# A change to a kernel

A Trainium2 kernel in raw Bass. Each change is traced through the code before it is run; then its result is given, and at the end why.

## The inputs

From the reference program:

~~~python
D_MODEL = 1024
BATCH = 1
SEQ = 1024
DEPTH = 2
CTX_LEN = 256
GRID_W = 64
NORM_EPS = 1e-6
N_MOD = 6
MIX_WIDTH = D_MODEL
SC_WIDTH = MIX_WIDTH // 2
SC_CONV = 3
SC_PAD_LEFT = 1
GLA_HEADS = 4
GLA_VALUE = MIX_WIDTH // 2
GLA_DV = GLA_VALUE // GLA_HEADS
GLA_DK = GLA_DV // 2
GLA_KEY = GLA_HEADS * GLA_DK
GLA_RANK = 16
GLA_TAU = 16.0
GLA_CHUNK = 64
EVEN_SIZES = (SC_WIDTH, SC_WIDTH, SC_WIDTH, GLA_KEY, GLA_VALUE)
EVEN_KV_SIZES = (GLA_KEY, GLA_VALUE, GLA_RANK, GLA_RANK)
EVEN_KV_START = 3 * SC_WIDTH + GLA_KEY + GLA_VALUE
EVEN_IN = EVEN_KV_START + GLA_KEY + GLA_VALUE + 2 * GLA_RANK
EVEN_OUT = SC_WIDTH + GLA_VALUE
LRU_WIDTH = MIX_WIDTH // 2
LRU_HEADS = 4
LRU_HEAD_DIM = LRU_WIDTH // LRU_HEADS
LRU_CONV = 4
LRU_PAD_LEFT = 2
LRU_C = 8.0
SG_WIDTH = MIX_WIDTH // 2
SG_GROUPS = 4
SG_GROUP_DIM = SG_WIDTH // SG_GROUPS
SG_CHUNK = 128
ODD_SIZES = (LRU_WIDTH, LRU_WIDTH, SG_WIDTH, SG_WIDTH)
ODD_IN = 2 * LRU_WIDTH + 2 * SG_WIDTH
N_EXPERTS = 16
~~~

The reference program's inputs, by name, type and shape:

~~~text
x: float32 [1, 1024, 1024]
c: float32 [1, 1024]
ctx: float32 [1, 256, 1024]
c_ctx: float32 [1024]
ada_w: float32 [2, 1024, 6144]
ada_b: float32 [2, 6144]
norm_mix_g: float32 [2, 1024]
norm_ffn_g: float32 [2, 1024]
norm_final_g: float32 [1024]
ev_w_in: float32 [1, 1024, 3104]
ev_conv_w: float32 [1, 3, 512]
ev_conv_b: float32 [1, 512]
ev_decay_up: float32 [1, 2, 16, 256]
ev_decay_b: float32 [1, 2, 256]
ev_norm_g: float32 [1, 512]
ev_w_out: float32 [1, 1024, 1024]
od_w_in: float32 [1, 1024, 2048]
od_conv_w: float32 [1, 4, 512]
od_conv_b: float32 [1, 512]
od_gate_a_w: float32 [1, 2, 4, 128, 128]
od_gate_a_b: float32 [1, 2, 512]
od_gate_x_w: float32 [1, 2, 4, 128, 128]
od_gate_x_b: float32 [1, 2, 512]
od_lambda: float32 [1, 2, 512]
od_sg_norm_g: float32 [1, 512]
od_sg_w: float32 [1, 4, 128, 128]
od_sg_b: float32 [1, 4, 128]
od_w_out: float32 [1, 1024, 1024]
moe_router: float32 [2, 1024, 16]
moe_w_gate: float32 [2, 16, 1024, 1024]
moe_w_up: float32 [2, 16, 1024, 1024]
moe_w_down: float32 [2, 16, 1024, 1024]
~~~

## The kernel

This version passes the check below. Parts that the changes do not touch are left out, as marked.

~~~python
from contextlib import ExitStack
import concourse.bass as bass
from concourse import mybir
F32 = mybir.dt.float32
F32R = mybir.dt.float32r
U32 = mybir.dt.uint32
ALU = mybir.AluOpType
ACT = mybir.ActivationFunctionType
AXX = mybir.AxisListType.X
P = 128
D = 1024
KC = D // P
TL = 8
TC = 2
NT = TL + TC
T = NT * P
LAT = TL * P
# ... lines 18 to 23 left out
NCH = T // CHUNK
# ... lines 25 to 28 left out
NE = 16
# ... lines 30 to 36 left out
VEC = {}
_row = 0
for _name, _n in (("c", 8), ("c_ctx", 8), ("mix_g", 16), ("ffn_g", 16), ("ev_conv_w", 12), ("ev_conv_b", 4),
                  ("decay_b", 4), ("ev_norm_g", 4), ("od_conv_w", 16), ("od_conv_b", 4), ("gate_a_b", 8),
                  ("gate_x_b", 8), ("lam", 8), ("sg_norm_g", 4)):
# ... lines 42 to 48 stand in the diff
            return ctx.enter_context(nc.semaphore(name))
        def sb(name, words, dt=F32):
# ... lines 51 to 57 left out
        vcol = sb("vcol", P)
        adab = sb("adab", 96)
        silc = sb("silc", 16)
        modc = sb("modc", 192)
        scg = sb("scg", 64)
        bc, bc_r = sb_twice("bc", 4 * D)
# ... lines 64 to 73 left out
        dec = sb("dec", 4 * NCH)
        lruc = sb("lruc", 24)
# ... lines 76 to 80 left out
        gcolT = sb("gcolT", 48)
        icolT = sb("icolT", 48, U32)
        gidx = sb("gidx", 4, U32)
        sm = sb("sm", 4 * NE)
        R_H, R_Hr = sb_twice("R_H", KC * T)
        R_C, R_Cr = sb_twice("R_C", KC * T)
        vrow, adab_row = R_C[:, 0:P], R_C[:, P:2 * P]
        R_M, R_Mr = sb_twice("R_M", 15360)
        R_W, R_Wr = sb_twice("R_W", 11264)
        hT = R_H[:, :].rearrange("p (k t) -> p k t", k=KC)
        cat = R_C[:, :].rearrange("p (k t) -> p k t", k=KC)
        vtok = R_M[:, 0:NT * 512].rearrange("p (t n) -> p t n", t=NT)
# ... lines 93 to 99 left out
        XN = R_W[:, 10240:11264]
# ... lines 101 to 106 left out
        XC = R_M[:, 0:5120].rearrange("p (c t) -> p c t", c=4)
        HL = R_M[:, 5120:9216].rearrange("p (c t) -> p c t", c=4)
        vln = R_M[:, 9216:13312].rearrange("p (t n) -> p t n", t=TL)
        sgw = R_M[:, 13312:13824].rearrange("p (g n) -> p g n", g=4)
        sgwT = R_M[:, 13824:14336].rearrange("p (g n) -> p g n", g=4)
        sgb = R_M[:, 14848:15360].rearrange("p (g n) -> p g n", g=4)
        cat1 = R_C[:, 0:8192].rearrange("p (k t) -> p k t", k=KC)
        gatew = R_C[:, 8192:10240].rearrange("p (m j) -> p m j", m=16)
        affT = R_M[:, 14336:15360]
# ... lines 116 to 130 left out
        tkv = R_C[:, 9472:9600]
        tki = R_C[:, 9600:9728].bitcast(U32)
        tmo = R_C[:, 8448:9472]
        sil, hid, eout = XB[0], XB[1], XN
        ps = ctx.enter_context(nc.psum_tensor("ps", [P, 8, BANK], F32))
        def wide(s, n):
            return ps[:, 3 * s:3 * s + 3, :].rearrange("p b n -> p (b n)")[:, 0:n]
        xres = nc.dram_tensor("xres", [T, D], F32).ap()
        xnd = nc.dram_tensor("xnd", [T, D], F32).ap()
# ... lines 140 to 149 left out
        stream = [ada_unit(0, 0, k) for k in range(KC)]
# ... lines 151 to 157 left out
        n_even = len(stream)
# ... lines 159 to 163 left out
        index = {key: i for i, (key, _) in enumerate(stream)}
        n_in_slot = [slot_of[:i + 1].count(slot_of[i]) for i in range(len(stream))]
        before = [max([j for j in range(i) if slot_of[j] == slot_of[i]], default=None) for i in range(len(stream))]
# ... lines 167 to 179 left out
        jobs = even_jobs + odd_jobs
        n_even_jobs = len(even_jobs)
# ... lines 182 to 186 left out
        norm0 = {"mix0": 0, "ffn0": NT, "mix1": 2 * NT, "ffn1": 3 * NT, "final": 3 * NT + TL}
        def sems(names):
            return [sem(n) for n in names.split()]
        s_const, s_zero, s_small = sems("s_const s_zero s_small")
        s_load = [sem(f"s_load{i}") for i in range(WS)]
        s_used, s_vt, s_vc, s_silc = sems("s_used s_vt s_vc s_silc")
        s_adar, s_adat, s_adac, s_scg = sems("s_adar s_adat s_adac s_scg")
        s_diag, s_bcp, s_bc = sems("s_diag s_bcp s_bc")
        s_dv, s_ac, s_po = sems("s_dv s_ac s_po")
        s_xl = sems("s_xl0 s_xl1")
        s_ss, s_sq, s_xn, s_tp, s_hd, s_ha = sems("s_ss s_sq s_xn s_tp s_hd s_ha")
        s_job, s_ja, s_jd, s_vm, s_ve = sems("s_job s_ja s_jd s_vm s_ve")
        s_dx, s_dl, s_eb, s_qk = sems("s_dx s_dl s_eb s_qk")
# ... lines 200 to 206 stand in the diff
        s_gd, s_gdc, s_gi, s_gic, s_si, s_sic = sems("s_gd s_gdc s_gi s_gic s_si s_sic")
        s_tx, s_txd, s_txa, s_sil, s_hid, s_hidc = sems("s_tx s_txd s_txa s_sil s_hid s_hidc")
        s_c1, s_c2, s_c3, s_c4, s_c5, s_c6, s_c7 = sems("s_c1 s_c2 s_c3 s_c4 s_c5 s_c6 s_c7")
        s_th, s_thd, s_tha, s_eo, s_eoc, s_sc, s_scc = sems("s_th s_thd s_tha s_eo s_eoc s_sc s_scc")
        s_gw, s_sgt, s_sgc, s_xc, s_vg, s_vn, s_vs, s_vq = sems("s_gw s_sgt s_sgc s_xc s_vg s_vn s_vs s_vq")
        s_sg, s_lc, s_le, s_lv, s_lq, s_l1, s_l2 = sems("s_sg s_lc s_le s_lv s_lq s_l1 s_l2")
        s_gf, s_fin = sems("s_gf s_fin")
        s_xst, s_nst = sems("s_xst0 s_xst1"), sem("s_nst")
        s_lg, s_mx, s_ex, s_af, s_aft, s_afc = sems("s_lg s_mx s_ex s_af s_aft s_afc")
        s_tk, s_tkt, s_idx, s_rt = sems("s_tk s_tkt s_idx s_rt")
        class Chain:
# ... lines 218 to 223 left out
            def do(self, ins):
                self.eng.wait_ge(self.s, self.mark(ins))
# ... lines 226 to 238 left out
        for n in range(norm0["final"] + TL):
            xl_count[n] = n // 2 + 1
        stored = [n for n in range(norm0["final"] + TL)
# ... lines 242 to 249 stand in the diff
                n_ada += 1
                used_when.append((s_used, n_ada))
            elif key[0] in ("v0", "v1"):
                used_when.append((s_vm, NT))
            elif key[0] in ("w0", "w1"):
                used_when.append((s_vm, NT + TL))
            else:
                kind, half = ("k", 0) if key[0] in "kq" else (key[0][:-1], int(key[0][-1]))
                kind = key[0] if key[0] in "kq" else kind
# ... lines 259 to 264 stand in the diff
            _, l, g, k = stream[i][0]
            if k == 0 and 3 * l + g > 0:
# ... lines 267 to 282 left out
        def norm_transposes(pe, n, bank, last):
            pe.wait_ge(s_xn, n + 1)
            if last is not None:
                pe.wait_ge(s_hd, last + 1)
                pe.wait_ge(s_ha, last + 1)
            for k in range(KC):
                ins = pe.transpose(ps[:, bank + k // 4, (k % 4) * P:(k % 4 + 1) * P], normed(n)[:, k * P:(k + 1) * P],
                                   ident[:, :])
            ins.then_inc(s_tp, 1)
# ... lines 292 to 309 left out
        def v_tile(pe, t, unit):
# ... lines 311 to 316 left out
            ins.then_inc(s_vm, 1)
# ... lines 318 to 328 left out
        def pe_even(pe):
# ... lines 330 to 352 left out
            for t in range(NT):
                if t >= 2:
                    pe.wait_ge(s_ve, t - 1)
                v_tile(pe, t, index[("v0",)])
            for i in range(index[("q",)], n_even):
                key = stream[i][0]
                if key[0] == "ada":
                    if key[1:] == (0, 1, 0):
                        pe.wait_ge(s_ve, NT)
# ... lines 362 to 370 left out
        def pe_gla(pe):
            for p in range(2):
                pe.wait_ge(s_qk, p + 1)
                for g in range(5):
                    n = 5 * p + g
                    if p == 0 and g == 0:
                        pe.wait_ge(s_ja, emptied["act"][n_even_jobs])
                        pe.wait_ge(s_jd, emptied["dve"][n_even_jobs])
# ... lines 379 to 386 left out
                for b in range(NCH // 4):
                    if b >= 2:
                        pe.wait_ge(s_tst, 2 * NCH * p + 8 * (b - 1))
                    for s in range(4 * b, 4 * b + 4):
                        for r in range(2):
                            c = order[r][s]
                            h0, t = 64 * (c % 2), c // 2
                            for hh in range(2):
                                ins = pe.matmul(ps[64 * hh:64 * hh + 64, 2 * (b % 2) + c % 2, (s % 4) * P:(s % 4 + 1) * P],
                                                ktok[h0:h0 + 64, t, r, 64 * hh:64 * hh + 64],
                                                vtok[h0:h0 + 64, t, (2 * p + hh) * P:(2 * p + hh + 1) * P],
                                                start=True, stop=True)
# ... lines 399 to 405 stand in the diff
                    for hh in range(2):
                        for r in range(2):
                            for tt in range(2):
                                t = 2 * g + tt
                                qd = (qT if r == 0 else kT)[64 * hh:64 * hh + 64, p, t * P:(t + 1) * P]
                                ins = pe.matmul(ps[:, 4 + hh, (2 * r + tt) * P:(2 * r + tt + 1) * P],
# ... lines 412 to 420 stand in the diff
                            o = ps[:, 6 + hh, tt * P:(tt + 1) * P]
                            vh = vtok[:, t, (2 * p + hh) * P:(2 * p + hh + 1) * P]
# ... lines 423 to 428 left out
                                        mm.append((o[:, cc * 64:(cc + 1) * 64], SIN[64 * hh:64 * hh + 64, r, c, :], qd))
# ... lines 430 to 439 stand in the diff
                n0 = (0 if l == 0 else 4) + m
# ... lines 441 to 447 left out
        def pe_wout(pe, l):
# ... lines 449 to 455 left out
            if l == 0:
                pe.wait_ge(s_of, 10)
            else:
                pe.wait_ge(s_cat, 1)
                pe.wait_ge(s_sge, TL)
                pe.wait_ge(s_ja, emptied["act"][len(jobs)])
            src = cat if l == 0 else cat1
            for i in range(nt + 3):
                if i < nt:
                    if i >= 2:
                        pe.wait_ge(s_x1, r0 + i - 1)
# ... lines 467 to 470 left out
                    ins.then_inc(s_y, 1)
# ... lines 472 to 527 left out
        def dve_ada(dve, own, a):
# ... lines 529 to 556 left out
        def act_even_job(act, own, j):
            kind, b, n, who = jobs[j]
            act.wait_ge(s_job, j + 1)
            w = wide(j % 2, n)
            if kind == "lr":
                ins = nc.scalar.copy(lrT[0:32, :], w[0:32, :])
            elif kind == "k":
                ins = nc.scalar.copy(kT[:, b, :], w)
            elif kind == "q":
                ins = nc.scalar.mul(qT[:, b, :], w, DK ** -0.5)
            elif kind == "g":
                ins = nc.scalar.activation(cat[:, 4 + b, :], w, ACT.Silu)
            elif kind == "cg":
                if b >= 2:
                    act.wait_ge(s_cv, b - 1)
                ins = nc.scalar.copy(TMP[b % 2], w)
            ins.then_inc(s_ja, 1)
        def act_decay(act, own, pd):
            t = TMP[2 + pd % 2]
            act.wait_ge(s_dx, pd + 1)
            own.do(nc.scalar.activation(t, t, ACT.Exp, scale=-1.0))
            nc.scalar.activation(t, t, ACT.Ln, bias=1.0).then_inc(s_dl, 1)
        def dve_decay_in(dve, pd):
            j = job_at[("dec", pd, False)]
            dve.wait_ge(s_job, j + 1)
            nc.vector.tensor_scalar(BX[:, pd, :], wide(j % 2, T), vcol[:, VEC["decay_b"] + pd:VEC["decay_b"] + pd + 1],
                                    None, ALU.add).then_inc(s_jd, 1)
            dve.wait_ge(s_jd, emptied["dve"][j + 1])
            nc.vector.scalar_tensor_tensor(out=TMP[2 + pd % 2], in0=BX[:, pd, :], scalar=-1.0, in1=BX[:, pd, :],
                                           op0=ALU.mult, op1=ALU.max).then_inc(s_dx, 1)
        def dve_decay_out(dve, own, pd):
            t, x = TMP[2 + pd % 2], BX[:, pd, :]
            dve.wait_ge(s_dl, pd + 1)
            own.do(nc.vector.scalar_tensor_tensor(out=t, in0=x, scalar=0.0, in1=t, op0=ALU.min, op1=ALU.subtract))
            if pd < 2:
                ins = nc.vector.tensor_tensor_scan(x, chunk0[:, :], t, 0.0, ALU.mult, ALU.add)
            else:
                ins = nc.vector.tensor_tensor_scan(BX[:, pd, ::-1], chunk0[:, :], t[:, ::-1], 0.0, ALU.mult, ALU.add)
            ins.then_inc(s_dsc, 1)
        def dve_even_job(dve, own, j):
            kind, b, n, who = jobs[j]
            dve.wait_ge(s_job, j + 1)
            w = wide(j % 2, n)
            if kind == "bg":
                dve.wait_ge(s_cv, b + 1)
                nc.vector.tensor_tensor(cat[:, b, :], cat[:, b, :], w, ALU.mult).then_inc(s_jd, 1)
                return
            p = TMP[b % 2]
            dve.wait_ge(s_ja, emptied["act"][job_at[("cg", b, False)] + 1])
            nc.vector.tensor_tensor(p, p, w, ALU.mult).then_inc(s_jd, 1)
            dve.wait_ge(s_jd, emptied["dve"][j + 1])
            w0 = VEC["ev_conv_w"] + b
            tap = [vcol[:, w0 + 4 * i:w0 + 4 * i + 1] for i in range(3)]
            o = cat[:, b, :]
            own.do(nc.vector.tensor_scalar(o, p, tap[1], vcol[:, VEC["ev_conv_b"] + b:VEC["ev_conv_b"] + b + 1],
                                           ALU.mult, ALU.add))
            for src, dst in (((0, GRID - 1), (1, GRID)), ((1, GRID), (0, GRID - 1))):
                tp = tap[0] if dst[0] == 1 else tap[2]
                p3 = p[:, 0:LAT].rearrange("p (r x) -> p r x", x=GRID)[:, :, src[0]:src[1]]
                o3 = o[:, 0:LAT].rearrange("p (r x) -> p r x", x=GRID)[:, :, dst[0]:dst[1]]
                nc.vector.scalar_tensor_tensor(out=o3, in0=p3, scalar=tp, in1=o3, op0=ALU.mult, op1=ALU.add)
                s0, d0 = (0, 1) if dst[0] == 1 else (1, 0)
# ... lines 619 to 624 stand in the diff
            if p == 0:
                act.wait_ge(s_dsc, 4)
# ... lines 627 to 633 left out
        def dve_decayed(dve, own, p):
            dve.wait_ge(s_eb, p + 1)
            if p == 0:
                dve.wait_ge(s_ja, emptied["act"][n_even_jobs])
# ... lines 638 to 645 left out
        def act_gla(act, own):
            act_exps(act, 0)
            act_exps(act, 1)
            for p in range(2):
                for g in range(5):
                    n = 5 * p + g
                    act.wait_ge(s_kt, n + 1)
                    nc.scalar.copy(ktok[:, 2 * g:2 * g + 2, :, :].rearrange("p t r d -> p (t r d)"),
                                   ps[:, n % 2, :]).then_inc(s_kc, 1)
                for s in range(NCH - 1):
                    n = NCH * p + s
                    for r in range(2):
                        act.wait_ge(s_tst, 2 * n + r + 1)
                        c, c1 = order[r][s], order[r][s + 1]
# ... lines 660 to 666 stand in the diff
                        act.wait_ge(s_qk, 2)
                    if n >= 2:
# ... lines 669 to 679 stand in the diff
            dve.wait_ge(s_job, n_even_jobs)
            own.do(nc.vector.memset(R_H[:, 7680:9728], 0.0))
            for p in range(2):
                for s in range(NCH):
# ... lines 684 to 686 left out
                    for r in range(2):
# ... lines 688 to 694 left out
                        else:
                            i = (2 * r + p) * NCH + order[r][s - 1]
                            dve.wait_ge(s_tst, 2 * (n - 1) + r + 1)
                            ins = nc.vector.scalar_tensor_tensor(out=TST[:, r, s % 2, :], in0=TST[:, r, (s - 1) % 2, :],
# ... lines 699 to 705 stand in the diff
                        dve.wait_ge(s_o, n - 1)
                    for r in range(2):
                        mask = (maskf, maskb)[r].bitcast(U32).unsqueeze(1).broadcast_to([P, 2, P])
                        for hh in range(2):
                            ins = nc.vector.copy_predicated(
# ... lines 711 to 726 stand in the diff
            for m, (_, blk, w) in enumerate(gate_rows(l)):
                for k in range(KC):
# ... lines 729 to 732 left out
                    nc.vector.tensor_scalar(diag[:, (n % 2) * P:(n % 2 + 1) * P], ident[:, :], modc[:, i:i + 1], None,
                                            ALU.mult).then_inc(s_diag, 1)
        def act_gates(act, l):
            for m, (row, _, _) in enumerate(gate_rows(l)):
                n0 = (0 if l == 0 else 4) + m
                act.wait_ge(s_bcp, KC * (n0 + 1))
                nc.scalar.copy(bc[:, row * D:(row + 1) * D], ps[:, 0:2, :].rearrange("p b n -> p (b n)")).then_inc(s_bc, 1)
        def dve_wout(dve, own, l):
# ... lines 741 to 747 left out
            for i in range(nt + 3):
                if i < nt:
                    n = n0 + i
                    dve.wait_ge(s_y, r0 + i + 1)
# ... lines 752 to 755 left out
                    nc.vector.tensor_tensor(XB[n % 2], XB[n % 2], y, ALU.add).then_inc(s_x1, 1)
# ... lines 757 to 783 left out
            nc.vector.tensor_copy(tkf[0:ne, :], tki[0:ne, :]).then_inc(s_tk, 1)
# ... lines 785 to 788 left out
            nc.vector.tensor_copy(gcolT[:, 0:ne], ps[:, 2, 0:ne]).then_inc(s_idx, 1)
        def act_wout(act, own, l):
            nt, n0, r0 = (NT, norm0["ffn0"], 0) if l == 0 else (TL, norm0["ffn1"], NT)
            act_gates(act, l)
            for i in range(nt + 3):
                if 1 <= i <= nt:
                    act_blocks(act, n0 + i - 1, l, 1, i - 1, 0)
                if i < nt:
                    n = n0 + i
                    act.wait_ge(s_x1, r0 + i + 1)
                    if i >= 1:
                        act.wait_ge(s_nst, 16 * (r0 + i))
                    act_square(act, n)
                    act_root(act, n)
                if 2 <= i <= nt + 1:
                    t, b, s0 = i - 2, 16 + 4 * (i % 2), 32 * (i % 2)
                    act.wait_ge(s_mx, r0 + t + 1)
                    if t >= 2:
                        act.wait_ge(s_aft, r0 + t - 1)
                    nc.scalar.activation(sm[:, s0:s0 + NE], ps[:, 2, 0:NE], ACT.Exp, bias=st[:, b + 1:b + 2],
                                         accum_out=st[:, b + 2:b + 3]).then_inc(s_ex, 1)
        def sp_wout(sp, l):
            nt, n0, r0 = (NT, norm0["ffn0"], 0) if l == 0 else (TL, norm0["ffn1"], NT)
            w = (I["ev_w_out"] if l == 0 else I["od_w_out"]).rearrange("l (k p) n -> (l p) k n", p=P)
            if l == 0:
                sp.wait_ge(s_job, n_even_jobs)
# ... lines 815 to 818 left out
                sp.wait_ge(s_of, 10)
            else:
                sp.wait_ge(s_job, len(jobs))
                sp.wait_ge(s_vm, NT + TL)
# ... lines 823 to 826 left out
            for i in range(nt + 1):
# ... lines 828 to 835 left out
                if i >= 1:
                    t, n = i - 1, n0 + i - 1
                    sp.wait_ge(s_x1, r0 + t + 1)
                    sp.dma_start(xres[t * P:(t + 1) * P, :], XB[n % 2]).then_inc(s_xst[n % 2], 16)
                    sp.wait_ge(s_xn, n + 1)
                    sp.dma_start(xnd[t * P:(t + 1) * P, :], XN).then_inc(s_nst, 16)
                if i == 0:
                    sp.dma_start(router[:, :].rearrange("p (k e) -> p k e", e=NE),
                                 I["moe_router"][l].rearrange("(k p) e -> p k e", p=P)).then_inc(s_rt, 16)
        def act_square(act, n):
            if not before_mixer(n):
                act.wait_ge(s_tp, n)
            squares = R_C[:, 3 * D:4 * D] if before_mixer(n) else XN
# ... lines 849 to 877 left out
        def sp_moe(sp, l):
            n0 = NE * l
            w = [I[x].rearrange("l e (j k p) n -> (l e j) p k n", j=4, p=P)
                 for x in ("moe_w_gate", "moe_w_up", "moe_w_down")]
            if l == 0:
                sp.wait_ge(s_o, 10)
            else:
                sp.wait_ge(s_sge, TL)
                sp.wait_ge(s_lru, 8)
            def load(m, e, e2, odd):
                u, slot = first_unit(l, m, e, odd)
                for j in range(4):
                    if isinstance(u, int) and u == 12 * NE * l + 4 and j == 3:
                        sp.wait_ge(s_lg, NT if l == 0 else NT + TL)
                    if not (isinstance(u, int) and u < 12 * NE * l + 8):
                        if l == 0:
                            sp.wait_ge(s_mm, u + j - 7)
                        else:
                            sp.wait_ge(s_lo, u + j - 7)
                    src = w[m][(n0 + e) * 4 + j] if isinstance(e, int) else \
                        w[m][bass.ds((n0 + e) * 4 + j, 1)].rearrange("a p k n -> p (a k) n")
                    sp.dma_start(raw[slot + j].rearrange("p (k n) -> p k n", k=2), src).then_inc(s_el[slot + j], 16)
            def step(e2, odd):
                for m in matrix_order(e2, odd, l):
                    load(*m)
            moe_steps(sp, step)
            load(2, NE - 1, NE // 2 - 1, 1)
        def pe_moe(pe, l):
# ... lines 906 to 996 left out
        def act_moe(act, l):
# ... lines 998 to 1081 left out
        def dve_moe(dve, l):
# ... lines 1083 to 1187 left out
        def pool_moe(pool, l):
            n0 = NE * l
            C = CAPC if l == 0 else 0
            def gather(count, first):
# ... lines 1192 to 1195 left out
                pool.tensor_copy(gidx[:, 0:1], icolT[:, bass.ds(e, 1)]).then_inc(s_gi, 1)
                if C:
                    if not first:
                        pool.wait_ge(s_gdc, n * 16)
                    pool.tensor_copy(gidx[0:C, 1:2], icolT[0:C, bass.ds(e + 32, 1)]).then_inc(s_gic, 1)
                pool.wait_ge(s_idx, l + 1)
                pool.wait_ge(s_gi, count)
                pool.indirect_dma_start(out=xg, out_offset=None, in_=xnd,
                                        in_offset=bass.IndirectOffsetOnAxis(ap=gidx[:, 0:1], axis=0)).then_inc(s_gd, 16)
                if C:
                    pool.wait_ge(s_idx, l + 1)
                    pool.wait_ge(s_gic, count)
                    pool.indirect_dma_start(out=xgc[0:C, :], out_offset=None, in_=xnd,
                                            in_offset=bass.IndirectOffsetOnAxis(ap=gidx[0:C, 1:2], axis=0)).then_inc(s_gdc, 16)
            def scatter(count, first):
                n, e = count - 1, count - 1 - n0
                pool.wait_ge(s_eo, count)
                if not first:
                    pool.wait_ge(s_sc, n * 16)
                    if C:
                        pool.wait_ge(s_scc, n * 16)
                pool.tensor_copy(gidx[:, 2:3], icolT[:, bass.ds(e, 1)]).then_inc(s_si, 1)
                if C:
                    pool.tensor_copy(gidx[0:C, 3:4], icolT[0:C, bass.ds(e + 32, 1)]).then_inc(s_sic, 1)
                pool.wait_ge(s_idx, l + 1)
                pool.wait_ge(s_si, count)
                pool.indirect_dma_start(out=xres, out_offset=bass.IndirectOffsetOnAxis(ap=gidx[:, 2:3], axis=0),
                                        in_=eout, in_offset=None, compute_op=ALU.add).then_inc(s_sc, 16)
                if C:
# ... lines 1225 to 1227 left out
                    pool.indirect_dma_start(out=xres, out_offset=bass.IndirectOffsetOnAxis(ap=gidx[0:C, 3:4], axis=0),
                                            in_=outc[0:C, :], in_offset=None, compute_op=ALU.add).then_inc(s_scc, 16)
# ... lines 1230 to 1244 left out
        def sp_final(sp):
            n0 = norm0["final"]
            sp.wait_ge(s_sc, 16 * 2 * NE)
            sp.wait_ge(s_eo, 2 * NE)
            sp.dma_start(bc[:, 0:D], I["norm_final_g"].partition_broadcast(P)).then_inc(s_gf, 16)
            for t in range(TL + 1):
                n = n0 + t
                if t < TL:
                    if t >= 2:
                        sp.wait_ge(s_xst[n % 2], 16 * xst_count[n - 2])
                    sp.dma_start(XB[n % 2], xres[t * P:(t + 1) * P, :]).then_inc(s_xl[n % 2], 16)
                if t >= 1:
                    m = n - 1
                    sp.wait_ge(s_fin, t)
                    sp.dma_start(out.rearrange("b t d -> (b t) d")[(t - 1) * P:t * P, :], XB[m % 2]).then_inc(s_xst[m % 2], 16)
            for b in range(2):
                sp.wait_ge(s_xst[b], 16 * max(xst_count[n] for n in xst_count if n % 2 == b))
        def act_final(act):
            for t in range(TL):
                n = norm0["final"] + t
                act.wait_ge(s_xl[n % 2], 16 * xl_count[n])
                nc.scalar.activation(XN, XB[n % 2], ACT.Square, accum_out=st[:, 4 * (n % 2):4 * (n % 2) + 1]).then_inc(s_ss, 1)
                act_root(act, n)
        def dve_final(dve, own):
            dve.wait_ge(s_gf, 16)
            for t in range(TL):
                n = norm0["final"] + t
                b = n % 2
                dve.wait_ge(s_sq, n + 1)
                own.do(nc.vector.reciprocal(st[:, 4 * b + 2:4 * b + 3], st[:, 4 * b + 1:4 * b + 2]))
                nc.vector.scalar_tensor_tensor(out=XB[b], in0=XB[b], scalar=st[:, 4 * b + 2:4 * b + 3], in1=bc[:, 0:D],
                                               op0=ALU.mult, op1=ALU.mult).then_inc(s_fin, 1)
        def pe_odd(pe):
            pe.wait_ge(s_gw, 64)
            for g in range(4):
                ins = pe.transpose(ps[:, 7, g * P:(g + 1) * P], sgw[:, g, :], ident[:, :])
            ins.then_inc(s_sgt, 1)
            n0 = norm0["mix1"]
            for t in range(NT):
                norm_transposes(pe, n0 + t, 2 * (t % 2), n0 + t - 2 if t >= 2 else None)
            pe.wait_ge(s_hd, n0 + NT)
            pe.wait_ge(s_ha, n0 + NT)
            pe.wait_ge(s_sgc, 1)
            j = n_even_jobs
            for kind, b in odd_order:
                if kind in ("ga", "gx"):
                    c, d = b // 2, b % 2
                    banks_free(pe, j)
                    pe.wait_ge(s_xc, c + 1)
                    m = (8 if kind == "gx" else 0) + 4 * d + c
                    for c0, cn in SPLIT:
                        ins = pe.matmul(wide(j % 2, T)[:, c0:c0 + cn], gatew[:, m, :], XC[:, c, c0:c0 + cn],
                                        start=True, stop=True)
                    ins.then_inc(s_job, 1)
                    j += 1
                elif kind == "v":
                    if b == 0:
                        unit_in(pe, index[("w0",)])
                        unit_in(pe, index[("w1",)])
                    if b >= 2:
                        pe.wait_ge(s_vg, b - 1)
                    v_tile(pe, b, index[("w0",)])
                else:
                    job(pe, j, index[(f"{kind}{b // 2}",)], b % 2)
                    j += 1
            pe.wait_ge(s_vn, TL)
            for t in range(TL):
                if t >= 2:
                    pe.wait_ge(s_sge, t - 1)
                for g in range(4):
                    ins = pe.matmul(ps[:, 6 + t % 2, g * P:(g + 1) * P], vln[:, t, g * P:(g + 1) * P], sgwT[:, g, :],
                                    start=True, stop=True)
                ins.then_inc(s_sg, 1)
        groups = {0: (0, 3), 1: (3, 6), 2: (6, 8)}
        def act_odd(act, own):
            act.wait_ge(s_sgt, 1)
            nc.scalar.copy(sgwT.rearrange("p g n -> p (g n)"), ps[:, 7, :]).then_inc(s_sgc, 1)
            n0 = norm0["mix1"]
            for t in range(NT + 1):
                if t < NT:
                    n = n0 + t
                    act.wait_ge(s_xl[n % 2], 16 * xl_count[n])
                    act_square(act, n)
                    act_root(act, n)
                if t >= 1:
                    act_blocks(act, n0 + t - 1, 1, 0, t - 1, 2 * ((t - 1) % 2))
            j = n_even_jobs
            for kind, b in odd_order:
                if kind == "v":
                    act.wait_ge(s_vm, NT + b + 1)
                    nc.scalar.activation(vln[:, b, :], ps[:, 6 + b % 2, :], ACT.Gelu_apprx_tanh).then_inc(s_vg, 1)
# ... lines 1336 to 1343 left out
                if kind == "xb":
                    nc.scalar.copy(TMP[b], w).then_inc(s_ja, 1)
                elif kind in ("gb", "u"):
                    nc.scalar.activation(cat1[:, b + (4 if kind == "u" else 0), :], w, ACT.Gelu_apprx_tanh).then_inc(s_ja, 1)
                else:
# ... lines 1349 to 1355 left out
                    nc.scalar.activation(TMP[x], w, ACT.Sigmoid, bias=vcol[:, v0:v0 + 1]).then_inc(s_ja, 1)
                    if x:
# ... lines 1358 to 1361 left out
                        nc.scalar.activation(TMP[0], TMP[0], ACT.Exp, scale=lruc[:, 16 + m:17 + m]).then_inc(s_le, 1)
# ... lines 1363 to 1365 left out
        def dve_odd(dve, own):
# ... lines 1367 to 1373 left out
            for kind, b in odd_order:
# ... lines 1375 to 1390 left out
                if kind == "xb":
                    dve.wait_ge(s_ja, emptied["act"][j + 1])
                    w0 = VEC["od_conv_w"] + b
# ... lines 1394 to 1408 left out
                elif kind == "gx":
# ... lines 1410 to 1425 left out
                    else:
# ... lines 1427 to 1432 left out
                        nc.vector.tensor_tensor(HL[:, c, :], HL[:, c, :], h[:, 0:LAT], ALU.add).then_inc(s_lru, 1)
                j += 1
            dve.wait_ge(s_lru, 8)
            dve.wait_ge(s_ja, emptied["act"][len(jobs)])
# ... lines 1437 to 1451 left out
        def _(pool):
# ... lines 1453 to 1463 left out
            own.do(pool.affine_select(out=maskf, in_=maskf, compare_op=ALU.is_ge, fill=0.0, base=0,
# ... lines 1465 to 1467 left out
            own.do(pool.affine_select(out=maskb, in_=maskb, compare_op=ALU.is_ge, fill=0.0, base=0,
                                      pattern=[[-1, P]], channel_multiplier=1))
# ... lines 1470 to 1477 stand in the diff
                if before[i] is not None:
                    sp.wait_ge(*used_when[before[i]])
                dst = ring[slot_of[i]]
                if stream[i][0][0] != "ada":
                    dst = dst.rearrange("p (k n) -> p k n", k=KC)
                sp.dma_start(dst, stream[i][1]).then_inc(s_load[slot_of[i]], 16)
            def load_x(n, t, src_lat, src_ctx):
                if n >= 2:
                    sp.wait_ge(s_xn, n - 1)
                sp.dma_start(XB[n % 2], tok_tile(src_lat, src_ctx, t)).then_inc(s_xl[n % 2], 16)
# ... lines 1488 to 1490 left out
            sp.dma_start(adab_row[0:96, :], flat(I["ada_b"]).rearrange("(r n) -> r n", n=P)).then_inc(s_small, 16)
# ... lines 1492 to 1495 left out
            for i in range(3, 8):
                load_unit(i)
            sp.dma_start(wlr[:, :].rearrange("p (k n) -> p k n", k=KC), ev_in[:, :, E_LR:E_LR + 2 * RANK]).then_inc(s_sw, 16)
            sp.wait_ge(s_zero, 1)
            for d in range(2):
                sp.dma_start(decup[RANK * d:RANK * (d + 1), 256 * d:256 * (d + 1)], I["ev_decay_up"][0, d]).then_inc(s_sw, 16)
            for t in range(2, NT):
# ... lines 1503 to 1537 stand in the diff
            act.wait_ge(s_vc, 1)
            s3 = silc[:, :].rearrange("p (k w) -> p k w", w=2)
            for w, name in enumerate(("c", "c_ctx")):
                nc.scalar.activation(s3[:, :, w], vcol[:, VEC[name]:VEC[name] + KC], ACT.Silu).then_inc(s_silc, 1)
            act.wait_ge(s_l1, 1)
            own.do(nc.scalar.activation(lruc[:, 8:16], lruc[:, 8:16], ACT.Exp, scale=-1.0))
            nc.scalar.activation(lruc[:, 8:16], lruc[:, 8:16], ACT.Ln, bias=1.0).then_inc(s_l2, 1)
            act.wait_ge(s_const, 2)
            for t in range(NT + 1):
# ... lines 1547 to 1549 left out
                    act_root(act, t)
                if t >= 1:
# ... lines 1552 to 1569 stand in the diff
            dve.wait_ge(s_vt, 1)
            nc.vector.tensor_copy(vcol[:, 0:NVEC], ps[:, 7, 0:NVEC]).then_inc(s_vc, 1)
            nc.vector.tensor_copy(adab[:, :], ps[:, 7, P:P + 96]).then_inc(s_vc, 1)
            dve.wait_ge(s_vc, 2)
            lam = vcol[:, VEC["lam"]:VEC["lam"] + 8]
            nc.vector.scalar_tensor_tensor(out=lruc[:, 8:16], in0=lam, scalar=-1.0, in1=lam,
# ... lines 1576 to 1579 left out
            nc.vector.tensor_scalar(lruc[:, 16:24], lruc[:, 0:8], -LRU_C, None, ALU.mult)
            nc.vector.tensor_scalar(lruc[:, 0:8], lruc[:, 0:8], LRU_C, None, ALU.mult).then_inc(s_lc, 1)
            dve_norm(dve, own, 0)
            dve_ada(dve, own, 0)
            dve.wait_ge(s_scg, 1)
            for t in range(NT + 1):
                if 1 <= t < NT:
# ... lines 1587 to 1616 stand in the diff
        "od_lambda", "od_sg_norm_g", "od_sg_w", "od_sg_b", "od_w_out",
        "moe_router", "moe_w_gate", "moe_w_up", "moe_w_down"]
# ... lines 1619 to 1631 left out
~~~

## The check

Each version is built for the chip and then run in the instruction-level simulator with its race detector on. The run must end, and the outputs must be finite and agree with the reference within bounds. A version can fail by a data race, a semaphore race, a deadlock, NaN or inf, wrong values, a read of memory that it has not written, or a refusal by the build. The simulator fills memory that was never written with NaN and refuses most reads of bytes that still belong to an earlier tile.

## Change 1, to the kernel above

~~~diff
--- before.py
+++ after.py
@@ -42,7 +42,7 @@
     VEC[_name] = _row
     _row += _n
 NVEC = _row
-def build(nc, I, out):
+def build(nc, I, out, upto=99, dbg=None):
     ctx = ExitStack()
     with ctx:
         def sem(name):
@@ -200,7 +200,7 @@
         s_kt, s_kc, s_up, s_tst, s_sin = sems("s_kt s_kc s_up s_tst s_sin")
         s_at, s_am, s_o, s_osq, s_ms, s_rs, s_of = sems("s_at s_am s_o s_osq s_ms s_rs s_of")
         s_wo = sems("s_wo0 s_wo1")
-        s_y, s_x1 = sems("s_y s_x1")
+        s_y, s_x1, s_ob = sems("s_y s_x1 s_ob")
         s_dsc, s_cv, s_sw, s_cat, s_sge, s_lru = sems("s_dsc s_cv s_sw s_cat s_sge s_lru")
         s_el = [sem(f"s_el{i}") for i in range(8)]
         s_hi, s_lo, s_mm, s_txh, s_txl = sems("s_hi s_lo s_mm s_txh s_txl")
@@ -242,8 +242,9 @@
                   if norm0["ffn0"] <= n < norm0["mix1"] or n >= norm0["ffn1"]]
         for n in stored:
             xst_count[n] = sum(1 for m in stored if m <= n and m % 2 == n % 2)
+        locals_sems = {}
         block = ctx.enter_context(nc.Block())
-        used_when, n_ada = [], 0
+        used_when, n_ada, n_job = [], 0, 0
         unit_jobs = {}
         for i, (key, _) in enumerate(stream):
             if key[0] == "ada":
@@ -259,6 +260,8 @@
                 unit_jobs[i] = [job_at[(kind, 2 * half + h, i >= n_even)] for h in range(2)]
                 used_when.append((s_job, unit_jobs[i][1] + 1))
         SPLIT = [(0, BANK), (BANK, BANK), (2 * BANK, T - 2 * BANK)]
+        def cols(c0, n):
+            return bass.ts(c0, n)
         def unit_in(pe, i):
             pe.wait_ge(s_load[slot_of[i]], 16 * n_in_slot[i])
         def ada(pe, i):
@@ -399,7 +402,7 @@
                     ins.then_inc(s_up, 1)
                 pe.wait_ge(s_sin, 2 * (NCH - 1) * (p + 1))
                 pe.wait_ge(s_tst, 2 * NCH * (p + 1))
-                for g in range(5):
+                def scores(g):
                     n = 5 * p + g
                     if n >= 1:
                         pe.wait_ge(s_am, n)
@@ -412,9 +415,12 @@
                                                 BX[64 * hh:64 * hh + 64, 2 * r + p, t * P:(t + 1) * P], qd,
                                                 start=True, stop=True)
                     ins.then_inc(s_at, 1)
+                def outputs(g):
+                    n = 5 * p + g
                     pe.wait_ge(s_am, n + 1)
                     if n >= 1:
-                        pe.wait_ge(s_of, n)
+                        pe.wait_ge(s_osq, n)
+                        pe.wait_ge(s_ob, n)
                     for hh in range(2):
                         for tt in range(2):
                             t = 2 * g + tt
@@ -430,10 +436,20 @@
                             for x, (oo, lhs, rhs) in enumerate(mm):
                                 ins = pe.matmul(oo, lhs, rhs, start=(x == 0), stop=(x == len(mm) - 1))
                     ins.then_inc(s_o, 1)
+                def means(g):
+                    n = 5 * p + g
                     pe.wait_ge(s_osq, n + 1)
                     if g >= 2:
                         pe.wait_ge(s_rs, n - 1)
                     pe.matmul(ps[:, n % 2, :], ones[:, :], SQ[n % 2], start=True, stop=True).then_inc(s_ms, 1)
+                scores(0)
+                for g in range(5):
+                    if g < 4:
+                        scores(g + 1)
+                    if g >= 1:
+                        means(g - 1)
+                    outputs(g)
+                means(4)
                 pe.wait_ge(s_of, 5 * (p + 1))
         def pe_gates_as_rows(pe, l):
             for m in range(4 if l == 0 else 2):
@@ -619,6 +635,7 @@
                 pc, oc = p[:, LAT + s0:LAT + s0 + CTX - 1], o[:, LAT + d0:LAT + d0 + CTX - 1]
                 ins = nc.vector.scalar_tensor_tensor(out=oc, in0=pc, scalar=tp, in1=oc, op0=ALU.mult, op1=ALU.add)
                 own.mark(ins) if dst[0] != 1 else own.do(ins)
+            ins2 = nc.vector.engine_nop() if False else None
             dve.wait_ge(s_dv, own.n)
             dve.sem_inc(s_cv, 1)
         def act_exps(act, p):
@@ -660,7 +677,7 @@
                         i = (2 * r + p) * NCH + c
                         nc.scalar.activation(SIN[:, r, c1, :], TST[:, r, s % 2, :], ACT.Copy,
                                              scale=dec[:, i:i + 1]).then_inc(s_sin, 1)
-                for g in range(5):
+                def squares(g):
                     n = 5 * p + g
                     act.wait_ge(s_o, n + 1)
                     if n == 0:
@@ -669,11 +686,18 @@
                         act.wait_ge(s_ms, n - 1)
                     nc.scalar.activation(SQ[n % 2].rearrange("p (h t) -> p h t", h=2), ps[:, 6:8, 0:256],
                                          ACT.Square).then_inc(s_osq, 1)
+                def reciprocal_roots(g):
+                    n = 5 * p + g
                     act.wait_ge(s_ms, n + 1)
                     if n >= 2:
                         act.wait_ge(s_of, n - 1)
                     own.do(nc.scalar.activation(RS[n % 2], ps[:, n % 2, :], ACT.Ln, bias=epsc[:, 0:1], scale=1.0 / P))
                     nc.scalar.activation(RS[n % 2], RS[n % 2], ACT.Exp, scale=-0.5).then_inc(s_rs, 1)
+                for g in range(5):
+                    if g >= 1:
+                        reciprocal_roots(g - 1)
+                    squares(g)
+                reciprocal_roots(4)
         def dve_gla(dve, own):
             dve_decayed(dve, own, 0)
             dve_decayed(dve, own, 1)
@@ -699,7 +723,7 @@
                                                                  scalar=dec[:, i:i + 1], in1=u,
                                                                  op0=ALU.mult, op1=ALU.add)
                         ins.then_inc(s_tst, 1)
-                for g in range(5):
+                def mask_scores(g):
                     n = 5 * p + g
                     dve.wait_ge(s_at, n + 1)
                     if n >= 2:
@@ -711,16 +735,30 @@
                                 attS[:, n % 2, r, 256 * hh:256 * (hh + 1)].rearrange("p (q i) -> p q i", q=2), mask,
                                 ps[:, 4 + hh, 256 * r:256 * (r + 1)].rearrange("p (q i) -> p q i", q=2))
                     ins.then_inc(s_am, 1)
-                    dve.wait_ge(s_rs, n + 1)
+                def gated(g):
+                    n = 5 * p + g
+                    dve.wait_ge(s_osq, n + 1)
                     for hh in range(2):
                         h = 2 * p + hh
                         o = cat[:, 4 + h, g * 256:(g + 1) * 256]
                         ins = nc.vector.scalar_tensor_tensor(out=o, in0=ps[:, 6 + hh, 0:256],
                                                              scalar=vcol[:, VEC["ev_norm_g"] + h:VEC["ev_norm_g"] + h + 1],
                                                              in1=o, op0=ALU.mult, op1=ALU.mult)
-                    own.do(ins)
+                    ins.then_inc(s_ob, 1)
+                def scaled(g):
+                    n = 5 * p + g
+                    dve.wait_ge(s_ob, n + 1)
+                    dve.wait_ge(s_rs, n + 1)
                     o = cat[:, 4 + 2 * p:6 + 2 * p, g * 256:(g + 1) * 256]
                     nc.vector.tensor_tensor(o, o, RS[n % 2].rearrange("p (h t) -> p h t", h=2), ALU.mult).then_inc(s_of, 1)
+                mask_scores(0)
+                for g in range(5):
+                    if g < 4:
+                        mask_scores(g + 1)
+                    if g >= 1:
+                        scaled(g - 1)
+                    gated(g)
+                scaled(4)
         def gate_rows(l):
             return [(0, 2, 0), (1, 2, 1), (2, 5, 0), (3, 5, 1)] if l == 0 else [(0, 2, 0), (2, 5, 0)]
         def dve_gates(dve, l):
@@ -1470,8 +1508,10 @@
             pool.affine_select(out=maskb[:, 0:CHUNK], in_=maskb[:, 0:CHUNK], compare_op=ALU.is_ge, fill=0.0,
                                base=CHUNK - 1, pattern=[[0, CHUNK]], channel_multiplier=-1).then_inc(s_const, 1)
             pool.memset(chunk0[:, :].rearrange("p (c i) -> p c i", i=CHUNK)[:, :, 0:1], 0.0).then_inc(s_const, 1)
-            pool_moe(pool, 0)
-            pool_moe(pool, 1)
+            if upto >= 5:
+                pool_moe(pool, 0)
+            if upto >= 7:
+                pool_moe(pool, 1)
         @block.sync
         def _(sp):
             def load_unit(i):
@@ -1503,35 +1543,50 @@
                 load_x(t, t, x_rows, c_rows)
             for i in range(8, n_even):
                 load_unit(i)
-            sp_wout(sp, 0)
-            sp_moe(sp, 0)
-            sp.wait_ge(s_mm, 12 * NE)
-            for i in range(n_even, n_even + 3):
-                if i != index[("w0",)]:
+            if upto >= 4:
+                sp_wout(sp, 0)
+            if upto >= 5:
+                sp_moe(sp, 0)
+            if upto >= 6:
+                sp.wait_ge(s_mm, 12 * NE)
+                for i in range(n_even, n_even + 3):
+                    if i != index[("w0",)]:
+                        load_unit(i)
+                sp.wait_ge(s_sc, 16 * NE)
+                sp.wait_ge(s_scc, 16 * NE)
+                for t in range(4):
+                    load_x(norm0["mix1"] + t, t, xres, xres[LAT:T, :])
+                sp.dma_start(gatew[:, 0:8, :], I["od_gate_a_w"].rearrange("l d h i j -> i (l d h) j")).then_inc(s_gw, 16)
+                sp.dma_start(gatew[:, 8:16, :], I["od_gate_x_w"].rearrange("l d h i j -> i (l d h) j")).then_inc(s_gw, 16)
+                sp.dma_start(sgw, I["od_sg_w"].rearrange("l g i j -> i (l g) j")).then_inc(s_gw, 16)
+                sp.dma_start(sgb, I["od_sg_b"].rearrange("l g i -> (l g) i").partition_broadcast(P)).then_inc(s_gw, 16)
+                for t in range(4, NT):
+                    load_x(norm0["mix1"] + t, t, xres, xres[LAT:T, :])
+                for i in range(n_even + 2, len(stream)):
                     load_unit(i)
-            sp.wait_ge(s_sc, 16 * NE)
-            sp.wait_ge(s_scc, 16 * NE)
-            sp.dma_start(gatew[:, 0:8, :], I["od_gate_a_w"].rearrange("l d h i j -> i (l d h) j")).then_inc(s_gw, 16)
-            sp.dma_start(gatew[:, 8:16, :], I["od_gate_x_w"].rearrange("l d h i j -> i (l d h) j")).then_inc(s_gw, 16)
-            sp.dma_start(sgw, I["od_sg_w"].rearrange("l g i j -> i (l g) j")).then_inc(s_gw, 16)
-            sp.dma_start(sgb, I["od_sg_b"].rearrange("l g i -> (l g) i").partition_broadcast(P)).then_inc(s_gw, 16)
-            for t in range(NT):
-                load_x(norm0["mix1"] + t, t, xres, xres[LAT:T, :])
-            for i in range(n_even + 2, len(stream)):
-                load_unit(i)
-            sp_wout(sp, 1)
-            sp_moe(sp, 1)
-            sp_final(sp)
+                sp_wout(sp, 1)
+            if upto >= 7:
+                sp_moe(sp, 1)
+                sp_final(sp)
+            if dbg is not None:
+                dbg(nc, sp, dict(hT=hT, R_H=R_H, R_C=R_C, R_M=R_M, R_W=R_W, modc=modc, scg=scg, vcol=vcol, tkv=tkv,
+                                 tki=tki, gcolT=gcolT, icolT=icolT, bc=bc, xres=xres, xnd=xnd, affT=affT, lruc=lruc,
+                                 XC=XC, HL=HL), dict(locals_sems))
         @block.tensor
         def _(pe):
             pe_start(pe)
-            pe_even(pe)
-            pe_gla(pe)
-            pe_wout(pe, 0)
-            pe_moe(pe, 0)
-            pe_odd(pe)
-            pe_wout(pe, 1)
-            pe_moe(pe, 1)
+            if upto >= 3:
+                pe_even(pe)
+            if upto >= 4:
+                pe_gla(pe)
+                pe_wout(pe, 0)
+            if upto >= 5:
+                pe_moe(pe, 0)
+            if upto >= 6:
+                pe_odd(pe)
+                pe_wout(pe, 1)
+            if upto >= 7:
+                pe_moe(pe, 1)
         @block.scalar
         def _(act):
             own = Chain(act, s_ac)
@@ -1552,18 +1607,23 @@
                     if t == 1:
                         act.wait_ge(s_scg, 1)
                     act_blocks(act, t - 1, 0, 0, t - 1, 2 * ((t - 1) % 2))
-            for j in range(n_even_jobs):
-                if jobs[j][3] == "act":
-                    act_even_job(act, own, j)
-                elif jobs[j][0] == "dec":
-                    act_decay(act, own, jobs[j][1])
-            act_gla(act, own)
-            act_wout(act, own, 0)
-            act_moe(act, 0)
-            act_odd(act, own)
-            act_wout(act, own, 1)
-            act_moe(act, 1)
-            act_final(act)
+            if upto >= 3:
+                for j in range(n_even_jobs):
+                    if jobs[j][3] == "act":
+                        act_even_job(act, own, j)
+                    elif jobs[j][0] == "dec":
+                        act_decay(act, own, jobs[j][1])
+            if upto >= 4:
+                act_gla(act, own)
+                act_wout(act, own, 0)
+            if upto >= 5:
+                act_moe(act, 0)
+            if upto >= 6:
+                act_odd(act, own)
+                act_wout(act, own, 1)
+            if upto >= 7:
+                act_moe(act, 1)
+                act_final(act)
         @block.vector
         def _(dve):
             own = Chain(dve, s_dv)
@@ -1587,30 +1647,35 @@
                     dve_norm(dve, own, t)
                 if t >= 1:
                     dve_blocks(dve, t - 1, 0, 0, t - 1, 2 * ((t - 1) % 2))
-            for pd in range(4):
-                dve_decay_in(dve, pd)
-                if pd >= 1:
-                    dve_decay_out(dve, own, pd - 1)
-            dve_decay_out(dve, own, 3)
-            for t in range(NT):
-                dve.wait_ge(s_vm, t + 1)
-                nc.vector.tensor_copy(vtok[:, t, :], ps[:, 6 + t % 2, :]).then_inc(s_ve, 1)
-            for i in range(index[("q",)], n_even):
-                key = stream[i][0]
-                if key[0] == "ada":
-                    if key[3] == KC - 1:
-                        dve_ada(dve, own, 3 * key[1] + key[2])
-                else:
-                    for j in unit_jobs[i]:
-                        if jobs[j][3] == "dve":
-                            dve_even_job(dve, own, j)
-            dve_gla(dve, own)
-            dve_wout(dve, own, 0)
-            dve_moe(dve, 0)
-            dve_odd(dve, own)
-            dve_wout(dve, own, 1)
-            dve_moe(dve, 1)
-            dve_final(dve, own)
+            if upto >= 3:
+                for pd in range(4):
+                    dve_decay_in(dve, pd)
+                    if pd >= 1:
+                        dve_decay_out(dve, own, pd - 1)
+                dve_decay_out(dve, own, 3)
+                for t in range(NT):
+                    dve.wait_ge(s_vm, t + 1)
+                    nc.vector.tensor_copy(vtok[:, t, :], ps[:, 6 + t % 2, :]).then_inc(s_ve, 1)
+                for i in range(index[("q",)], n_even):
+                    key = stream[i][0]
+                    if key[0] == "ada":
+                        if key[3] == KC - 1:
+                            dve_ada(dve, own, 3 * key[1] + key[2])
+                    else:
+                        for j in unit_jobs[i]:
+                            if jobs[j][3] == "dve":
+                                dve_even_job(dve, own, j)
+            if upto >= 4:
+                dve_gla(dve, own)
+                dve_wout(dve, own, 0)
+            if upto >= 5:
+                dve_moe(dve, 0)
+            if upto >= 6:
+                dve_odd(dve, own)
+                dve_wout(dve, own, 1)
+            if upto >= 7:
+                dve_moe(dve, 1)
+                dve_final(dve, own)
 _INS = ["x", "c", "ctx", "c_ctx", "ada_w", "ada_b", "norm_mix_g", "norm_ffn_g", "norm_final_g",
         "ev_w_in", "ev_conv_w", "ev_conv_b", "ev_decay_up", "ev_decay_b", "ev_norm_g", "ev_w_out",
         "od_w_in", "od_conv_w", "od_conv_b", "od_gate_a_w", "od_gate_a_b", "od_gate_x_w", "od_gate_x_b",
~~~

### Trace

1. Hunks in the diff's order.
 - `build(nc, I, out, upto=99, dbg=None)`: two defaults.
 - `s_ob`: one more semaphore.
 - `locals_sems`, `n_job`, `cols`, and `ins2 = ... if False else None`: Python names only.
 - `pe_gla`: the loop over g becomes `scores`, `outputs`, `means`. Banks 4, 5 hold scores, 6, 7 outputs, n % 2 means. Semaphores: s_at, s_am, s_o, s_osq, s_ob, s_ms, s_rs, s_of.
 - `act_gla`: `squares` and `reciprocal_roots` (SQ, RS).
 - `dve_gla`: `mask_scores`, `gated`, `scaled`. `own.do(ins)` is replaced by `s_ob`.
 - Engine blocks: guarded by `upto`.
 - `sync` block: guards, plus a new order. Four `load_x` calls of mix1 now stand before the four `s_gw` DMAs, and the rest after them.

2. The plain names. `upto` defaults to 99, so every guard from 3 to 7 is true, and with `dbg=None` no debug call happens. `cols` has no printed caller. `nc.vector.engine_nop() if False else None` never evaluates the call. None of these emits an instruction.

3. Banks 4 and 5. PE order is scores(0), scores(1), outputs(0), scores(2), means(0), outputs(1), and so on. Does scores(1) overwrite scores that DVE is still reading? It has `pe.wait_ge(s_am, n)`, which is s_am >= 1, and that arrives with the last `copy_predicated` of mask_scores(0). The same holds at n = 5, where s_am >= 5 covers group 4 of the first pass.

4. attS has two slots. mask_scores(2) writes slot 0 and waits `s_o >= n - 1` = 1, so outputs(0) has finished reading. mask_scores(1) writes slot 1, zeroed by the earlier memset. At n = 5 it waits for s_o >= 4, and outputs(3) was the last reader of slot 1.

5. Banks 6 and 7. The wait on s_of before the next outputs is gone, replaced by s_osq >= n and s_ob >= n. The readers of these banks are the Square on ACT and the two `scalar_tensor_tensor` in gated. Can ACT and DVE read one bank together, which the Trainium skill calls a collision even for two reads? gated(n) begins with `dve.wait_ge(s_osq, n + 1)`, so the Square precedes it. outputs(n + 1) waits for both readers.

6. gated to scaled. Removing `own.do(ins)` drops a wait on s_dv, but scaled starts with `dve.wait_ge(s_ob, n + 1)`, raised by the second of gated's two instructions on a FIFO engine. The cat bytes are therefore written before they are read.

7. SQ, RS and the mean banks. squares(2) waits s_ms >= 1, so means(0) has read SQ[0]. reciprocal_roots(2) waits s_of >= 1, so scaled(0) has read RS[0]. means(2) writes bank 0 after s_rs >= 1. Means 5 and 6 skip that wait, but the first pass ended with `pe.wait_ge(s_of, 5 * (p + 1))`, which implies five finished roots.

8. Does the pipeline advance by itself?
 - mask_scores(1) needs scores(1), which needs s_am = 1.
 - outputs(0) raises s_o to 1, squares(0) raises s_osq to 1, gated(0) raises s_ob to 1.
 - scores(2) needs s_am = 2, already given. means(0) raises s_ms to 1, reciprocal_roots(0) raises s_rs to 1, scaled(0) raises s_of to 1.
 - outputs(1) needs s_am 2, s_osq 1, s_ob 1, all present; squares(1) follows.
 - Middle trip g = 3: PE runs scores(4) with s_am >= 4, means(2) with s_osq >= 3, s_rs >= 1, then outputs(3).
 - Last: means(4) needs squares(4), which follows outputs(4). No cycle appears.

9. `qd` inside outputs. The line setting it is among the omitted ones. The printed output slice is 64 columns wide while the scores' `qd` is 128, so outputs must already set its own.

10. The sync block. norm0 with NT = 10 gives mix1 = 20. SP, after the waits on s_sc and s_scc, now issues load_x for n = 20, 21, 22, 23. Each has `if n >= 2: sp.wait_ge(s_xn, n - 1)`.
 - n = 20 waits s_xn >= 19; n = 21 waits s_xn >= 20. The ffn0 tiles 10 to 19 bring s_xn to 20, so both go.
 - n = 22 waits s_xn >= 21, so tile 20, the first of mix1, must be normalised.
 - n = 23 waits s_xn >= 22.
 Only after these does SP reach the four DMAs with `.then_inc(s_gw, 16)`.

11. What does s_xn = 21 need? The unit is one per tile: `pe.wait_ge(s_xn, n + 1)` in norm_transposes and `sp.wait_ge(s_xn, n + 1)` in sp_wout both read it so. The normalisation scale comes from ACT's square and root; the printed dve_final shows this dependence with `dve.wait_ge(s_sq, n + 1)`. The body of dve_norm is left out, but a normalised tile 20 requires that statistic.

12. Where is ACT then? act_odd opens with `act.wait_ge(s_sgt, 1)`, before its loop reaches `act_square(act, n)` and `act_root(act, n)` for n = 20. So tile 20's statistic waits for s_sgt.

13. Who raises s_sgt? pe_odd, whose first line is `pe.wait_ge(s_gw, 64)`; it then transposes sgw and does `ins.then_inc(s_sgt, 1)`. The value 64 is exactly four increments of 16, all now behind SP's n = 22 wait.

14. The ring is closed: SP waits on s_xn 21, which needs tile 20's root on ACT; ACT waits on s_sgt; PE waits on s_gw 64; SP would issue those DMAs after its wait. Could another queue carry them? The printed s_gw DMAs are all `sp.dma_start`, and a wait on SP holds everything behind it. In the old order the gate loads came before every load_x, so s_gw reached 64 with no dependence on tile 20.

15. Does an earlier event fail first? The gatew, sgw and sgb destinations sit behind the same s_sc and s_scc waits as before, and the moved load_x also follows them, so xres is complete when read. Steps 3 to 9 left no race in the changed attention part.

16. Weighing: the attention reshuffle appears ordered, its riskiest access being the next outputs into banks 6 and 7, closed by s_osq and s_ob. The mix1 load order gives a four-engine cycle that no schedule avoids. The forecast is a deadlock at the start of the odd layer.

Verdict before the run: it deadlocks (chance of passing: 3 in 100).

### Result

The version deadlocked.

~~~text
DeadlockException: Deadlock detected!
simulate(): machine quiescent with 54 timeline(s) still parked — deadlock:
  core 0 I-10624: parked on SemWait { wait: SyncWait { sync_type: semaphore, id: 123, ant_name: Some("s_sq"), wait_mode: sem_ge_imm, wait_value: Some(21), wait_reg: None }, receive_overhead_ns: 7 }
  core 0 I-267: parked on SemWait { wait: SyncWait { sync_type: semaphore, id: 227, ant_name: Some("s_idx"), wait_mode: sem_ge_imm, wait_value: Some(2), wait_reg: None }, receive_overhead_ns: 8 }
  core 0 I-5092: parked on SemWait { wait: SyncWait { sync_type: semaphore, id: 199, ant_name: Some("s_gw"), wait_mode: sem_ge_imm, wait_value: Some(64), wait_reg: None }, receive_overhead_ns: 29 }
[cut]
~~~

## Trying a fix

Step 14 found this fault. The cut message agrees: I-5092 is parked on `s_gw` >= 64 and I-10624 on `s_sq` >= 21, tile 20's root. Only loads 20 and 21 need no mix1 tile, so the repair puts just those two ahead of the gate DMAs.

~~~diff
--- before.py
+++ after.py
@@ -1555,5 +1555,5 @@
                 sp.wait_ge(s_sc, 16 * NE)
                 sp.wait_ge(s_scc, 16 * NE)
-                for t in range(4):
+                for t in range(2):
                     load_x(norm0["mix1"] + t, t, xres, xres[LAT:T, :])
                 sp.dma_start(gatew[:, 0:8, :], I["od_gate_a_w"].rearrange("l d h i j -> i (l d h) j")).then_inc(s_gw, 16)
@@ -1561,5 +1561,5 @@
                 sp.dma_start(sgw, I["od_sg_w"].rearrange("l g i j -> i (l g) j")).then_inc(s_gw, 16)
                 sp.dma_start(sgb, I["od_sg_b"].rearrange("l g i -> (l g) i").partition_broadcast(P)).then_inc(s_gw, 16)
-                for t in range(4, NT):
+                for t in range(2, NT):
                     load_x(norm0["mix1"] + t, t, xres, xres[LAT:T, :])
                 for i in range(n_even + 2, len(stream)):
~~~

Loads 20 and 21 wait for `s_xn` 19 and 20, which the ffn0 tiles supply, so SP reaches all four `s_gw` DMAs and the ring opens. Each tile is still loaded once, so the `s_xl` counts hold. Both early loads stay behind the `s_sc` and `s_scc` waits. The remaining risk is a fault in the odd layer or a late race report that the deadlock hid; the printed orders suggest neither. Chance of passing: 92 in 100.

The patched version passed the check.

The pass confirms that holding back loads 22 and 23 opens the ring, and that no second fault showed behind it in the simulator; the patched version was not run on a chip. The patch cures the fault and adds no wait. It gives up the early issue of tiles 22 and 23, half of the four loads that change 1 moved ahead. The attention hunks ran in the same build and were not tested alone.

## Why change 1 failed

The deciding rule comes from the code: SP issues in program order, so a wait holds back everything after it, including a DMA that the wait itself depends on through other engines. Before the change, the gate DMAs were issued before any mix1 `load_x`, so their count depended on no mix1 tile.

A chip would hang too, since these are the kernel's own semaphore waits; not run there.

The trace in hindsight. Steps 10 to 14 decided it, and they hold. Step 11 rested on the left-out body of `dve_norm`; the parked wait for `s_sq` 21 bears it out. Step 9 rested on the left-out line that sets `qd`, and step 4 took the memset to cover attS, whose placement is not printed. The patched version leaves the attention reshuffle as change 1 wrote it, so its pass supports steps 3 to 9, in the simulator only.

To carry over. When DMAs are reordered on one queue, list the wait each moved DMA now sits behind, and follow that semaphore through the other engines to see whether any of them first waits for the DMA that was delayed.
